# A change to a kernel

A Trainium2 kernel in Tile. Each change is traced through the code before it is run; then its result is given, and at the end why.

## The inputs

From the reference program:

~~~python
D_MODEL = 1024
BATCH = 1
SEQ = 1024
DEPTH = 1
DEC_BATCH = 1
DEC_SEQ = 32
PAST_LEN = 512
CHUNK = 64
H_A = 4
DK_A = 128
DV_A = 256
GATE_RANK = 16
GATE_TAU = 16.0
H_B = 8
HD_B = 64
BAND_CHUNKS = 8
REL_CLIP = 128
D_FF = 2816
CONV_W = 3
PLE_DIM = 256
EPS = 1e-6
QK_A = H_A * DK_A
V_A = H_A * DV_A
W_B = H_B * HD_B
REACH = BAND_CHUNKS * CHUNK
IN_SIZES = (QK_A, QK_A, V_A, V_A, GATE_RANK, W_B, W_B, W_B, D_MODEL, D_MODEL)
N_IN = sum(IN_SIZES)
kernel_name = 'hybrid_gla_chunkband_stream_step'
_drawn_inputs = setup_inputs
def setup_inputs(seed: int = 0) -> dict:
    key = jax.random.key(seed)
    ks = iter(jax.random.split(key, 32))
    nrm = lambda shape, scale: scale * jax.random.normal(next(ks), shape, jnp.float32)
    gain = lambda shape: 1.0 + nrm(shape, 0.01)
    lc = min(REACH, PAST_LEN)
    return {
        'x_prompt': nrm((BATCH, SEQ, D_MODEL), 1.0),
        'x_sample': nrm((DEC_BATCH, DEC_SEQ, D_MODEL), 1.0),
        'cache_attn_k': nrm((DEPTH, DEC_BATCH, lc, H_B, HD_B), 1.0),
        'cache_attn_v': nrm((DEPTH, DEC_BATCH, lc, H_B, HD_B), 1.0),
        'state_gla': nrm((DEPTH, DEC_BATCH, H_A, DK_A, DV_A), 1.0),
        'state_conv': nrm((DEPTH, DEC_BATCH, CONV_W - 1, D_FF), 1.0),
        'p_prompt': nrm((DEPTH, BATCH, SEQ, PLE_DIM), 1.0),
        'p_sample': nrm((DEPTH, DEC_BATCH, DEC_SEQ, PLE_DIM), 1.0),
        'g_pre_mix': gain((DEPTH, D_MODEL)),
        'w_in': nrm((DEPTH, D_MODEL, N_IN), D_MODEL ** -0.5),
        'w_a2': nrm((DEPTH, GATE_RANK, QK_A), GATE_RANK ** -0.5),
        'b_a2': nrm((DEPTH, QK_A), 0.1),
        'g_gla': gain((DEPTH, V_A)),
        'rel_bias': nrm((DEPTH, H_B, 2 * REL_CLIP + 1), 0.1),
        'w_br_a': nrm((DEPTH, V_A, D_MODEL), V_A ** -0.5),
        'w_br_b': nrm((DEPTH, W_B, D_MODEL), W_B ** -0.5),
        'w_out': nrm((DEPTH, D_MODEL, D_MODEL), D_MODEL ** -0.5),
        'g_post_mix': gain((DEPTH, D_MODEL)),
        'g_pre_ffn': gain((DEPTH, D_MODEL)),
        'w_up': nrm((DEPTH, D_MODEL, 2 * D_FF), D_MODEL ** -0.5),
        'conv_w': nrm((DEPTH, CONV_W, D_FF), CONV_W ** -0.5),
        'conv_b': nrm((DEPTH, D_FF), 0.02),
        'w_down': nrm((DEPTH, D_FF, D_MODEL), D_FF ** -0.5),
        'g_post_ffn': gain((DEPTH, D_MODEL)),
        'g_pre_ple': gain((DEPTH, D_MODEL)),
        'w_ple_gate': nrm((DEPTH, D_MODEL, D_MODEL), D_MODEL ** -0.5),
        'w_ple': nrm((DEPTH, PLE_DIM, D_MODEL), PLE_DIM ** -0.5),
        'g_post_ple': gain((DEPTH, D_MODEL)),
    }
def setup_inputs(seed=0):
    import zlib
    import numpy as np
    out = dict(_drawn_inputs(seed))
    spreads = {}
    factors = {'g_pre_mix': 3.649,
     'g_gla': 36.903,
     'rel_bias': 19.592,
     'g_post_mix': 35.787,
     'g_pre_ffn': 32.343,
     'conv_b': 21.021,
     'g_post_ffn': 196.482,
     'g_pre_ple': 193.336,
     'g_post_ple': 200.0,
     'cache_attn_k': 8.0,
     'cache_attn_v': 8.0,
     'state_conv': 4.205}
    for name, (base, spread) in spreads.items():
        noise = np.random.default_rng([zlib.crc32(name.encode()), seed]).standard_normal(out[name].shape)
        drawn = base * np.exp(spread * noise) if base else spread * noise
        out[name] = __import__('jax').numpy.asarray(drawn.astype(out[name].dtype))
    for name, factor in factors.items():
        out[name] = (out[name] * factor).astype(out[name].dtype)
    return out
~~~

## The kernel

This version passes the check below. Parts that the changes do not touch are left out, as marked.

~~~python
import contextlib
import itertools
import numpy as np
import concourse.bass as bass
import concourse.bacc as bacc
import concourse.tile as tile
from concourse import mybir
from concourse.bass_utils import run_bass_kernel_spmd
from concourse.masks import make_identity
F32 = mybir.dt.float32
F32R = mybir.dt.float32r
U8 = mybir.dt.uint8
AF = mybir.ActivationFunctionType
ALU = mybir.AluOpType
P = 128
D = 1024
KT = 8
NP = 1024
NS = 32
T = NP + NS
CHUNKS = ((0, 352), (352, 704), (704, 1056))
NC = len(CHUNKS)
# ... lines 23 to 87 left out
WS_ENG = (0, 0, 0, 0)
# ... lines 89 to 98 left out
SUM_ENG = 2
LO_ENG = 2
def emit(tc, a):
    nc = tc.nc
    ve, ac, po, pe, dma = nc.vector, nc.scalar, nc.gpsimd, nc.tensor, nc.sync
    uid = [0]
    E3 = (ve, ac, po)
# ... lines 106 to 108 left out
    def pool(name, bufs=1, side="left"):
        return tc.alloc_tile_pool(name=name, bufs=bufs, side=side, reuse_waits="tile")
    def tl(p, shape, dt=F32, tag=None, bufs=None):
        tag = tag or nm("t")
        kw = {} if bufs is None else {"bufs": bufs}
        return p.tile(list(shape), dt, name=nm(tag), tag=tag, **kw)
    psum = tc.alloc_tile_pool(name="psum", bufs=1, space=bass.MemoryType.PSUM, reuse_waits="tile")
    banks = [6, 2, 0]
    dram = tc.alloc_tile_pool(name="dram", bufs=1, space=bass.MemoryType.DRAM)
    def low(n):
        return tc.high_priority(offset=-n) if n else contextlib.nullcontext()
    def hp_if(f):
        return tc.high_priority() if f else contextlib.nullcontext()
    def repsum(spec):
        nonlocal psum
        psum.release()
        psum = tc.alloc_tile_pool(name=nm("psum"), bufs=1, space=bass.MemoryType.PSUM, reuse_waits="tile")
        banks[:] = spec
    def ps_mm():
        return tl(psum, [P, 512], tag="mm", bufs=banks[0])
    def ps_two():
        return tl(psum, [P, 2, 512], tag="two", bufs=banks[2])
    def ps_one():
        return tl(psum, [P, 512], tag="one", bufs=banks[1])
    cst = pool("cst")
    wp = pool("wp")
    ev = pool("ev0")
    evb = [4]
    def evt():
        return tl(ev, [P, T], tag="ev", bufs=evb[0])
# ... lines 139 to 144 left out
    for key, t in (("D", onesM), ("H", onesH)):
# ... lines 146 to 150 left out
    def chunk(c):
        return slice(*CHUNKS[c])
# ... lines 153 to 161 left out
    def weights(src, eng=po, parts=1):
        raw = tl(wp, [P, KT, P], tag="raw", bufs=2)
# ... lines 164 to 179 left out
        order = list(range(count))
# ... lines 181 to 188 left out
    def product(ps, hi, lo, blocks, xh, xl, first=True, last=True):
        n = len(blocks)
        for i, (b, kt) in enumerate(blocks):
            h, l = hi[b // 4][:, b % 4], lo[b // 4][:, b % 4]
            pe.matmul(ps, h, xh(kt), start=(first and i == 0), stop=False)
            pe.matmul(ps, h, xl(kt), start=False, stop=False)
            pe.matmul(ps, l, xh(kt), start=False, stop=(last and i == n - 1))
    def split_hi_lo(hi, lo, src):
        ac.activation(hi, src, AF.Copy)
        ve.tensor_tensor(lo, src, hi, op=ALU.subtract)
# ... lines 199 to 202 left out
        ps = ps_one()[:, :n]
# ... lines 204 to 217 left out
        ac.activation(y0, y0, AF.Exp, scale=-0.5)
        ve.tensor_tensor(t, y0, y0, op=ALU.mult)
        ve.scalar_tensor_tensor(t, t, -0.5, ps, op0=ALU.mult, op1=ALU.mult)
        ve.scalar_tensor_tensor(out, t, 1.5, y0, op0=ALU.add, op1=ALU.mult)
    def sum_squares(acc, i, src, eps_term, tmp, add=ve):
# ... lines 223 to 232 left out
    HT, HC = T // 2, T // 4
    one, two = slice(0, HT), slice(HT, T)
    HK = KT // 2
    up1, up2 = slice(0, HK), slice(HK, KT)
    def v2(t):
        return t.rearrange("p (j c) -> p j c", j=2)
    def ps_pair():
        return tl(psum, [P, 2, 512], tag="two", bufs=banks[2])
# ... lines 241 to 243 left out
    order = tc.manual_schedule(engines={mybir.EngineType.PE, mybir.EngineType.DVE, mybir.EngineType.Activation})
# ... lines 245 to 264 left out
    def raw_load(src, parts=1):
        raw = tl(wp, [P, KT, P], tag="raw", bufs=2)
# ... lines 267 to 270 left out
    def raw_split(raw, p=wp, eng=ve, n=KT // 2, names=("whi", "wlo"), bufs=4):
# ... lines 272 to 285 left out
    raws = [raw_load(a["w_ple"][0], 4)]
# ... lines 287 to 320 left out
        for j, ps in enumerate(ys[h.start][1]):
            ac.activation(y[:, j * HC : (j + 1) * HC], ps, AF.Ln)
        ac.activation(y, y, AF.Exp, scale=-0.5)
    def x_inverse(h):
        y, parts = ys[h.start]
        t = rs = tl(st, [P, HT], tag="rs", bufs=1)
        ve.tensor_tensor(t, y, y, op=ALU.mult)
        for j, ps in enumerate(parts):
            s = slice(j * HC, (j + 1) * HC)
            ve.scalar_tensor_tensor(t[:, s], t[:, s], -0.5, ps, op0=ALU.mult, op1=ALU.mult)
        ve.scalar_tensor_tensor(rs, t, 1.5, y, op0=ALU.add, op1=ALU.mult)
# ... lines 332 to 341 left out
    def first_split(n):
        if n < 4:
            wfirst[n] = next(raw_split(raws[n]))
            return
        h, l = [tl(dp, [P, KT, P], F32R, tag="raw2", bufs=2) for x in "hl"]
        ac.activation(h, raws[n], AF.Copy)
        ve.tensor_tensor(l, raws[n], h, op=ALU.subtract)
        wfirst[n] = [[t[:, :HK], t[:, HK:]] for t in (h, l)]
    def first_load(n):
        raws.append(raw_load(a["w_in"][(QB0, KB0, VB0)[n]]))
    parts = raw_split(raws[0], n=2)
# ... lines 353 to 375 left out
    zs, evac = {}, None
    for g, (n, c) in enumerate(PLE):
        s = chunk(c)
        hi, lo = wple[n // 4]
        ps = ps_mm()[:, : s.stop - s.start]
# ... lines 381 to 383 left out
        def evac(n=n, c=c, s=s, ps=ps):
            if c == 0:
                zs[n] = tl(st, [P, T], tag="z", bufs=1) if n % 5 == 1 else evt()
            ac.activation(zs[n][:, s], ps, AF.Copy)
            if c == NC - 1:
                ac.dma_start(d_pl[n], zs[n])
# ... lines 390 to 404 left out
        for j, ps in enumerate(pss):
# ... lines 406 to 416 left out
        for j, ps in enumerate(pss):
# ... lines 418 to 420 left out
    N = {(0, 0): [lambda: x_low(one, 3), alr_weights, lambda: x_square(two, 3)], (0, 2): [lambda: x_add(two, 2), lambda: first_split(3)],
# ... lines 422 to 497 left out
    d_gb = tl(dram, [8, P, T], tag="d_gb")
    repsum((0, 0, 4))
    dq = pool("dq")
    def in_strassen(n1, n2, f, d1, d2, gain=None):
        raw = early.pop("raw", None)
# ... lines 503 to 506 left out
        a11, a12, a21, a22 = raw[0][:, up1], raw[0][:, up2], raw[1][:, up1], raw[1][:, up2]
# ... lines 508 to 530 left out
        p1 = v2(tl(dq, [P, HT], tag="p1", bufs=1))
        q = v2(tl(dq, [P, HT], tag="c22", bufs=1))
        X = ps_pair()
# ... lines 534 to 540 left out
        s1 = plus(a21, a22, ALU.add)
        s2 = plus(s1, a11, ALU.subtract)
# ... lines 543 to 545 left out
        ve.tensor_tensor(c12, p1, Y_, op=ALU.add)
# ... lines 547 to 549 left out
        ve.tensor_tensor(q, p1, Z_, op=ALU.add)
# ... lines 551 to 553 left out
        s3 = plus(a11, a21, ALU.subtract)
        mul(Y, weight(s3), "t3", False, True)
        ve.tensor_tensor(c22, q, Y_, op=ALU.add)
        s4 = plus(a12, s2, ALU.subtract)
        mul(Z, weight(s4), "b22", False, True)
        ve.tensor_tensor(c12, c12, Z_, op=ALU.add)
# ... lines 560 to 564 left out
        ve.tensor_tensor(c21, p1, Y_, op=ALU.add)
# ... lines 566 to 579 left out
    ev = pool("ev")
    evb[0] = 6
# ... lines 582 to 591 left out
    def to_tile(t, eng=0, scale=1.0):
# ... lines 593 to 598 left out
    d_tb = tl(dram, [8, P, T], tag="d_tb")
# ... lines 600 to 605 left out
    B, HA, X, R, S = {}, {}, {}, {}, {}
    def blocks(t, m):
        return t.rearrange("p (n s) -> p n s", s=2 * m)
    def mover(box, i, scale=1.0, done=None):
        def evac(ps, s):
            d = box()
            if s.start == 0:
                d[i] = evt()
            ac.activation(d[i][:, s], ps, AF.Copy, scale=scale)
            if s.stop == T and done:
                done(d[i])
        return evac
# ... lines 618 to 622 left out
    def band_tiles(hp):
        box = lambda: B.setdefault(hp, {})
        return [(KB0 + hp, mover(box, "k", 1.0, keep_rows(a["o_kp"], a["o_ks"], hp))), (QB0 + hp, mover(box, "q", 0.125)),
                (VB0 + hp, mover(box, "v", 1.0, keep_rows(a["o_vp"], a["o_vs"], hp)))]
    def head_tiles(h):
        def rows_by_chunk(i, scale):
            def evac(ps, s):
                g, a = HA[h], s.start
                while a < s.stop:
                    n, o = divmod(a, P if i else 256)
                    of = lambda b: ps[:, a - s.start : b - s.start]
                    if a >= NP:
                        b = s.stop
                        ac.activation(g["ps"][:, NS * i : NS * i + NS], of(b), AF.Copy, scale=scale)
                    else:
                        b = min(s.stop, (n + 1) * (P if i else 256))
                        d = g["pc"][:, n // 2, 448 - n % 2 * P + o :] if i else g["pc"][:, n, o:]
                        ac.activation(d[:, : b - a], of(b), AF.Copy, scale=scale)
                    a = b
            return evac
        def store(i):
            return lambda t: dma.dma_start(d_kq[i], t)
        box, scale = lambda: HA.setdefault(h, {}), float(P ** -0.5)
# ... lines 646 to 654 left out
    tiles = gate_tiles[:1] + [t for hp in (1, 2, 3) for t in band_tiles(hp)] + head_tiles(0) + gate_tiles[1:2]
    tiles += [t for h in (1, 2, 3) for t in head_tiles(h)] + gate_tiles[2:]
    tiles += [(n2, None) for n2 in range(3)]
    OB, GB = {}, {}
    FIRST = len(tiles) - 3
    units = [(i, c) for i in range(FIRST) for c in range(NC)]
    units += [(FIRST + n, c) for n, c in ((0, 0), (1, 0), (0, 1), (1, 1), (0, 2), (1, 2))]
    fill = {"raw": {}, "w": {}, "at": 0, "load": 0, "split": 0, "now": None, "done": []}
    def load_tile():
        i = fill["load"]
        if i < len(tiles):
            fill["raw"][i] = tl(wp, [P, KT, P], tag="raw", bufs=2)
            dma.dma_start(fill["raw"][i], a["w_in" if i < FIRST else "w_br_b"][tiles[i][0]])
            fill["load"] += 1
    def split_tile():
        i = fill["split"]
        if i < fill["load"]:
            for half in range(2):
                split_half(half)
    def split_half(half):
        i = fill["split"]
        if i < fill["load"]:
            raw = fill["raw"][i][:, up2 if half else up1]
            h, l = [tl(wp, [P, HK, P], F32R, tag=t, bufs=4) for t in ("whi", "wlo")]
            split_hi_lo(h, l, raw)
            for ws, t in zip(fill["w"].setdefault(i, ([], [])), (h, l)):
                ws.append(t)
# ... lines 682 to 691 stand in the diff
            ve.tensor_tensor(GB[n][:, s], ps, GB[n][:, s], op=ALU.mult)
            if last:
                dma.dma_start(d_tb[n], GB[n])
        return evac
    def unit_parts(i, c):
        hi, lo = fill["w"][i]
        s = chunk(c)
        if i < FIRST:
            jobs = [(KT, 0, xh, xl, lambda ps: tiles[i][1](ps, s))]
        else:
            jobs = [(KT // 2, n, OB["h"], OB["l"], times_gate(2 * tiles[i][0] + n, s, c == NC - 1)) for n in range(2)]
        at = 0
        for cnt, n, h, l, evac in jobs:
            ps = (ps_one if (i, c, n) == (FIRST + 1, NC - 1, 0) else ps_mm)()[:, : s.stop - s.start]
            for k in range(cnt):
# ... lines 707 to 711 left out
                at += 1
                if k == cnt - 1:
                    fill["done"].append(lambda ps=ps, evac=evac: evac(ps))
                if at % 3 == 0:
                    yield
        yield
    def piece():
        if fill["now"] is None:
            if fill["at"] == len(units):
                return
            fill["now"] = unit_parts(*units[fill["at"]]), 0
        parts, n = fill["now"]
        next(parts)
        fill["now"] = (parts, n + 1) if n < 2 else None
        if n == 0:
            i, c = units[fill["at"]]
# ... lines 728 to 731 left out
        if n == 2:
            fill["at"] += 1
# ... lines 734 to 737 left out
    def band_constants():
        raw = tl(bp, [P, 640], tag="s", bufs=3)[:80, :512]
        mf = tl(bp, [P, 7, 64], tag="mf")
        po.memset(raw, 0.0)
# ... lines 742 to 746 left out
        for c in range(2):
            for l in range(7):
                yield
                m = 1 << l
                po.memset(mf[:, l], 1.0)
                v = mf[:, l].rearrange("p (n m) -> p n m", m=m)
                pat = [[-2 * m, 64 // m], [0, m]]
                po.affine_select(out=v, in_=v, pattern=pat, compare_op=ALU.is_ge, fill=0.0, base=(c - 1) * m, channel_multiplier=1)
                pat = [[2 * m, 64 // m], [0, m]]
                po.affine_select(out=v, in_=v, pattern=pat, compare_op=ALU.is_ge, fill=0.0, base=(2 - c) * m - 1, channel_multiplier=-1)
# ... lines 757 to 759 left out
    def band_loads(hp):
        d = B.setdefault(hp, {})
# ... lines 762 to 765 left out
    def prepare(g):
        hp, hd = divmod(g, 2)
        d = B[hp]
        r = slice(64 * hd, 64 * hd + 64)
# ... lines 770 to 779 left out
        parts = [(slice(0, HT), d["k"][:, one]), (slice(HT, T), d["k"][:, two]), (slice(T, T + 512), d["kc"])]
# ... lines 781 to 799 left out
        ps = ps_one()
        for j in range(8):
            pe.transpose(ps[:, 64 * j : 64 * j + 64], d["v"][r, j * P : (j + 1) * P], ident[r, r])
        src = ps.rearrange("p (j f) -> p j f", f=64)
# ... lines 804 to 807 left out
        ps = ps_one()
# ... lines 809 to 815 left out
    def band_head(hp, hd):
# ... lines 817 to 837 left out
        def transposed(parts, nq, out):
# ... lines 839 to 841 left out
            tv = tp[: parts[0][2], : len(parts) * nq].rearrange("p (b q) -> p b q", q=nq)
# ... lines 843 to 848 left out
        def pair(t):
            use = [range(max(0, 2 * t + j - 4), 2 * t + j + 1) for j in range(2)]
            both = [k for k in use[0] if k in use[1]]
            full = len(use[1]) == 5
            at = {(k, j): 2 * i + j for i, k in enumerate(both) for j in range(2)}
# ... lines 854 to 857 left out
            def first(j):
# ... lines 859 to 869 left out
            def third():
                vs = d[hd][3]
                ps = ps_one()
                work = [(k, 0, 2) for k in both] + [(k, j, j + 1) for j in range(2) for k in use[j] if k not in both]
# ... lines 874 to 880 left out
        def sample():
            got = {}
            def first():
# ... lines 884 to 900 left out
    d_wa = tl(dram, [HK, P, 4, HK * P], tag="d_wa")
    def branch_quarter(i, j, m):
        return a["w_br_a"][4 * i + m, :, HK * j : HK * j + HK].rearrange("p k c -> p (k c)")
# ... lines 904 to 921 left out
        ps = ps_one()
# ... lines 923 to 928 left out
    def decays(h):
# ... lines 930 to 942 left out
        ac.activation(ua, ua, AF.Exp, scale=-1.0)
        yield
        ac.activation(ua, ua, AF.Ln, bias=1.0)
# ... lines 946 to 962 left out
        to, of = [t.rearrange("p (s c j) -> p s c j", c=2, j=P) for t in (both[:, 1, :NP], b[:, :NP])]
# ... lines 964 to 970 left out
        bo, ps = blocks(both[:, 1], 1), g["ps"]
        of = g["pc"][:, :, 320:576].rearrange("p s (c j e) -> p s c j e", c=2, e=2)[..., 1]
        to = bass.AP(of.tensor, g["pc"].offset + 256, [of.ap[0], of.ap[1], [320, 2], [1, 64]])
# ... lines 974 to 983 left out
    order = tc.manual_schedule(engines={mybir.EngineType.PE, mybir.EngineType.DVE, mybir.EngineType.Activation})
# ... lines 985 to 1061 left out
        ps = ps_one()
# ... lines 1063 to 1084 left out
    def exponentials(u, ls):
        g, h, s, t0, nt = seg(u)
        x = X[u]
        for l in ls:
# ... lines 1089 to 1094 left out
            if l == 6:
                for o in range(0, 256, 64):
                    later, n = o // 64 % 2, (t0 + o) // P
# ... lines 1098 to 1113 left out
                    ve.tensor_tensor(x[:, 6:8, 256:nt], x[:, 6:8, 256:nt], g["ps"][:, : 2 * NS].rearrange("p (a j) -> p a j", a=2), op=ALU.mult)
# ... lines 1115 to 1139 left out
    def level_products(u, between):
# ... lines 1141 to 1146 left out
        def to(i, l, w):
# ... lines 1148 to 1163 left out
        ps = ps_one()[:, :P]
# ... lines 1165 to 1180 left out
    def score_copies(u, ls):
        r = R[u]
        sc = r["sc"] = scores[0]
        for l in ls:
# ... lines 1185 to 1192 left out
            to = bass.AP(sc.tensor, sc.offset, [sc.ap[0], [P + m, 2], [2 * m, 64 // m], [1, m]])
# ... lines 1194 to 1223 left out
        ps = r["o"] = ps_one()
# ... lines 1225 to 1249 left out
    def parts_of(u):
        r, nt = R[u], seg(u)[4]
        parts = [(P, i, r["o"][:, 256 * i : 256 * i + 256]) for i in range(2)]
        return parts + ([(NS, 2, r["us"][:NS, 256:512])] if nt > 256 else [])
    def squares_a(u):
        r = R[u]
        parts = parts_of(u)
# ... lines 1257 to 1260 left out
        for w, i, ps in parts:
# ... lines 1262 to 1269 left out
        ac.activation(y, y, AF.Exp, scale=-0.5)
        v, rs = r["sums"][:, :n], tl(gp, [P, 3], tag="rs", bufs=2)[:, :n]
        ve.scalar_tensor_tensor(v, y, -0.5, v, op0=ALU.mult, op1=ALU.mult)
        ve.tensor_tensor(v, v, y, op=ALU.mult)
        ve.scalar_tensor_tensor(rs, v, 1.5, y, op0=ALU.add, op1=ALU.mult)
# ... lines 1275 to 1277 left out
        for w, i, ps in parts_of(u):
# ... lines 1279 to 1281 left out
        ps = r["ot"] = ps_one()
# ... lines 1283 to 1307 left out
        po.dma_start(d_ws[i, m], y[m], accum_op=ALU.add)
    head(0)
    pc, of = HA[0]["pc"], d_kq[:, :, :NP].rearrange("i p (s j) -> i p s j", s=4)
# ... lines 1311 to 1357 left out
    for u in range(16):
# ... lines 1359 to 1372 left out
        if s == 3:
            next(chain, None)
        def states():
# ... lines 1376 to 1380 left out
            if s == 3:
                next(chain, None)
# ... lines 1383 to 1409 left out
        if s == 3:
            next(chain, None)
# ... lines 1412 to 1426 left out
        if u >= 12:
            next(rows_times, None)
        flush()
        n = (5, 4, 2, 0)[s]
        steps_of(lambda: next(chain, None), n - n // 2)
        piece()
        if s < 2 and h:
            turn_values(h, 4 + 4 * s)
        steps_of(lambda: next(chain, None), n // 2)
        piece()
        if u == 14:
            while fill["at"] < 3 * FIRST:
                piece()
                flush()
            xp.release()
            key_copies(15)
# ... lines 1443 to 1449 stand in the diff
            gate_rows(1)
        roots(u)
        if u < 14 and fill["at"] + (fill["now"] or (0, 0))[1] / 3 < need[u]:
            piece()
        if u == 13:
            next(rows_times, None)
            gate_rows(0)
    flush()
    piece()
    flush()
    piece()
    flush()
    output_copies(15)
    output_turns(15)
    results(15)
    while fill["at"] < len(units):
        if fill["at"] == len(units) - 1 and fill["now"] is None:
# ... lines 1467 to 1495 stand in the diff
            for k in range(HK):
                dma.dma_start(raw_row(k), d_oa[k])
# ... lines 1498 to 1661 stand in the diff
    repsum((3, 1, 2))
    d_x1 = tl(dram, [8, P, T], tag="d_x1")
    d_hn = tl(dram, [8, P, T], tag="d_hn")
    hh, hl = mh, ml
    zp = pool("zp")
    wo = pool("wo")
    def split_into(p, src, n, eng=ve):
        raw = tl(wp, [P, KT, P], tag="raw", bufs=2)
        dma.dma_start(raw, src)
        hi, lo = [], []
        for b in (slice(0, KT // 2), slice(KT // 2, KT)):
            hi.append(tl(p, [P, KT // 2, P], F32R, tag="ahi", bufs=n))
            lo.append(tl(p, [P, KT // 2, P], F32R, tag="alo", bufs=n))
            ac.activation(hi[-1], raw[:, b], AF.Copy)
            eng.tensor_tensor(lo[-1], raw[:, b], hi[-1], op=ALU.subtract)
# ... lines 1677 to 1682 left out
        ac.activation(y, y, AF.Exp, scale=-0.5)
        ve.tensor_tensor(t, y, y, op=ALU.mult)
        ve.scalar_tensor_tensor(t, t, -0.5, ps, op0=ALU.mult, op1=ALU.mult)
        ve.scalar_tensor_tensor(out, t, 1.5, y, op0=ALU.add, op1=ALU.mult)
    def squares(tmp, acc, i, src, later=False):
        if i == 0:
            ac.activation(acc, src, AF.Square)
            return None
        sq = tl(tmp, [P, 2, CW], tag="sq", bufs=2 if tmp is zp else 1)
        ac.activation(sq, src, AF.Square)
# ... lines 1693 to 1697 left out
        if later:
# ... lines 1699 to 1703 left out
    def norm_steps(tmp, c, z, acc, g, resid, keep, g_next, dst, spill=None, used=(CW,) * 4):
        s = chunk(c)
# ... lines 1706 to 1721 left out
        def load(i):
            res.append(tl(tmp, [P, 2, CW], tag="res", bufs=nres))
# ... lines 1724 to 1730 left out
        for i in range(nres):
            load(i)
# ... lines 1733 to 1738 left out
        for i in range(KT // 2):
# ... lines 1740 to 1743 left out
            if len(res) < KT // 2:
                load(len(res))
            po.dma_start(both(keep, i), zs[i])
# ... lines 1747 to 1759 left out
        for i in range(KT // 2):
            times(i, g_next, rstd(s))
            if spill is not None:
                po.dma_start(both(spill, i), zs[i])
            n = used[i]
            if n:
                ac.activation(dst(i)[0][:, :, :n], zs[i][:, :, :n], AF.Copy)
            if i:
                low_half(i - 1)
# ... lines 1769 to 1776 stand in the diff
        for i in range(count):
            next(norm, None)
    def out_weights(n):
        if n < KT:
            wout[n] = weights(a["w_out"][n], ve) if n < 2 else split_into(wo, a["w_out"][n], 12)
    upraw, wup = {}, {}
    def up_load(i):
        if i < len(AHEAD):
            if i % 5 < 2:
                upraw[i] = tl(wp, [P, KT, P], tag="raw", bufs=2)
# ... lines 1787 to 1789 left out
    def up_split(i, p):
        if i < len(AHEAD):
            h, l = [tl(wp, [P, HK, P], F32R, tag=t, bufs=4) for t in ("whi", "wlo")]
            split_hi_lo(h, l, upraw[i][:, p * HK : p * HK + HK])
            wup[i, p] = h, l
    out_weights(0)
    out_weights(1)
    for c in range(NC):
        s = chunk(c)
        z = tl(zp, [P, KT, CW], tag="z", bufs=2)
        acc = tl(zp, [P, 2, CW], tag="accz", bufs=1)
        for n in range(KT):
            hi, lo = wout[n]
            ps = ps_mm()
# ... lines 1804 to 1811 stand in the diff
                up_load(n - 3)
            if c == NC - 1 and n in (4, 5):
                up_split(n - 4, 0)
                up_split(n - 4, 1)
            if n % 2 == 0:
                sq = acc if n == 0 else tl(zp, [P, 2, CW], tag="sq", bufs=2)
            ac.activation(sq[:, n % 2], ps[:, :CW], AF.Square)
            ac.activation(z[:, n], ps[:, :CW], AF.Copy, scale=col(G_POST_MIX + n))
            if n == 3:
                ve.scalar_tensor_tensor(acc, sq, 4 * EPS, acc, op0=ALU.add, op1=ALU.add)
            elif n % 2 and n > 1:
# ... lines 1823 to 1826 left out
        norm = norm_steps(zp, c, z, acc, None, a["x"], d_x1, G_PRE_FFN,
                          lambda i, s=s: [t[:, 2 * i : 2 * i + 2, s] for t in (hh, hl)], d_hn,
                          (min(CW, max(0, HT - s.start)),) * 2 + (CW,) * 2)
        if c < NC - 1:
            next(norm)
# ... lines 1832 to 1835 left out
    wo.release()
    d_b = tl(dram, [7, HD, P, T // 2], tag="d_b")
    fp = pool("fp", side="right")
    GW = 2 + NP + 2 + NS
    def up_buffers(f):
        gx = tl(fp, [P, GW], tag="gx", bufs=3)
        av = tl(fp, [P, T], tag="av", bufs=3)
        po.memset(gx[:, 0:2], 0.0)
        po.tensor_copy(gx[:, NP + 2 : NP + 4], convst[:, f])
# ... lines 1845 to 1848 left out
    def activate_steps(f, gx, av):
# ... lines 1850 to 1856 left out
        po.tensor_copy(convo[:, f, 0:2], gx[:, NP : NP + 2])
        po.tensor_copy(convo[:, f, 2:4], gx[:, GW - 2 : GW])
# ... lines 1859 to 1862 left out
        for o, g, neg in ((slice(0, HT), slice(0, HT), not top), (slice(HT, NP), slice(HT, NP), top), (slice(NP, T), slice(NP + 2, None), top)):
# ... lines 1864 to 1868 left out
        def to(x, q, **kw):
            o = d_b[q, k].rearrange("q p t -> p q t")
            po.dma_start(o, x if len(x.shape) == 3 else x.unsqueeze(1).to_broadcast([P, o.shape[1], HT]), **kw)
        both, sm = av.rearrange("p (q t) -> p q t", q=2), gc[:, :HT] if f == FT - 1 else tl(sw, [P, HT], tag="sm", bufs=1)
        ve.tensor_tensor(sm, av[:, one], av[:, two], op=ALU.add)
        if top:
            to(both, slice(0, 5, 4))
            to(sm, slice(1, 4))
        else:
            to(both, slice(5, 7))
            to(av[:, two], slice(2, 5, 2), accum_op=ALU.add)
            to(sm, slice(3, 4), accum_op=ALU.add)
    d_e = tl(dram, [len(AHEAD), P, T], tag="d_e")
    XS = {}
    def quarter_sums():
        XS["b11"] = [t[:, up1, one] for t in (hh, hl)]
        XS["b21"] = [t[:, up2, one] for t in (hh, hl)]
        XS["b22"] = [t[:, up2, two] for t in (hh, hl)]
        XS["t4"] = [t[:, up1, two] for t in (hh, hl)]
        XS["t3"] = [tl(sr, [P, HK, HT], F32R, tag="t3" + x) for x in "hl"]
        for n in ("t1", "t2"):
            XS[n] = [tl(sp, [P, HK, HT], F32R, tag=n + x, bufs=1) for x in "hl"]
        of = (("t4", HK, one), ("t1", 0, one), ("t3", 0, two), ("t2", HK, two))
# ... lines 1892 to 1904 left out
        for k in range(HK):
            b11, b22, b12, b21 = [XS[f"t{n}"][1].bitcast(F32)[:, k] for n in range(1, 5)]
            t = dict(zip(("t1", "t3", "t2"), p1_tiles(2) + [tl(sw, [P, HT], tag="c22", bufs=1)]), t4=tl(sw, [P, HT], tag="ws", bufs=3))
# ... lines 1908 to 1921 left out
    def ahead_product(X, i, p, js=(0, 1)):
        h, l = wup[i, p]
        xh_, xl_ = [t[:, p * HK : p * HK + HK] for t in (hh, hl)]
# ... lines 1925 to 1930 left out
    def ahead_out(X, av, p, js=(0, 1)):
# ... lines 1932 to 1936 left out
    def up_ahead():
        X, av, done, at = {}, {}, [], [0]
# ... lines 1939 to 1941 left out
        def step(i, p, js, after=()):
# ... lines 1943 to 1983 left out
    def up_strassen(f):
        raw = [tl(wp, [P, KT, P], tag="raw", bufs=2), sw_raw()[:, : KT * P].rearrange("p (k c) -> p k c", c=P)]
        for r, n in zip(raw, (f, FT + f)):
            dma.dma_start(r, a["w_up"][n])
        a11, a12, a21, a22 = raw[0][:, up1], raw[0][:, up2], raw[1][:, up1], raw[1][:, up2]
# ... lines 1989 to 2011 left out
        p1 = v2(p1_tiles(1)[0])
# ... lines 2013 to 2021 left out
        if not ahead:
            X = ps_pair()
# ... lines 2024 to 2026 left out
        s1 = plus(a21, a22, ALU.add, WS_ENG[0])
        s2 = plus(s1, a11, ALU.subtract, WS_ENG[1])
        if f == FT - 1:
# ... lines 2030 to 2035 left out
            s3 = plus(a11, a21, ALU.subtract, WS_ENG[2])
# ... lines 2037 to 2039 left out
            V, U = ps_pair(), ps_pair()
            V_, U_ = V[:, :, :HC], U[:, :, :HC]
            W = ps_pair()
# ... lines 2043 to 2060 left out
        ve.tensor_tensor(c12, p1, Y_, op=ALU.add)
# ... lines 2062 to 2066 left out
        ve.tensor_tensor(q, p1, Z_, op=ALU.add)
# ... lines 2068 to 2070 left out
        s3 = plus(a11, a21, ALU.subtract, WS_ENG[2])
# ... lines 2072 to 2075 left out
        ve.tensor_tensor(c12, c12, Z_, op=ALU.add)
        mul(Y, weight(a22, WL_ENG[6]), "t4", False, True)
        ve.tensor_tensor(c21, p1, Y_, op=ALU.add)
# ... lines 2079 to 2089 left out
    sx = pool("sx", side="right")
# ... lines 2091 to 2097 left out
    WSRC = (quarter_of(0, 0), d_ws[1], d_ws[2], quarter_of(1, 1), quarter_of(0, 1), d_ws[0], d_ws[3])
# ... lines 2099 to 2102 left out
    order = tc.manual_schedule(engines={mybir.EngineType.PE, mybir.EngineType.DVE, mybir.EngineType.Activation, mybir.EngineType.SP})
    order.__enter__()
    raws, rows = {}, {}
# ... lines 2106 to 2121 left out
    def row_split(p, i):
# ... lines 2123 to 2125 left out
        at = (6 * p + i) % 9
# ... lines 2127 to 2129 left out
    def gate_ahead(n):
        raw = []
        def load():
# ... lines 2133 to 2140 left out
    wraw, wsp = {}, {}
    def w_load(u):
        if u < NU:
            src = WSRC[u // 4][u % 4].rearrange("p (k c) -> p k c", c=P)
# ... lines 2145 to 2164 left out
    X = {}
    z = None
    def down_out(p, m):
        ps = X[m][:, :, :HC]
# ... lines 2169 to 2177 left out
    def square_sum(acc, i, src, later=False):
# ... lines 2179 to 2197 left out
        ve.tensor_tensor(l, acc, h, op=ALU.subtract)
        return h, l
    def spare_sums(ms, h, l):
        W = 132
# ... lines 2202 to 2216 left out
    def inverse(out, parts, load=True):
# ... lines 2218 to 2223 left out
        for ps, s in parts:
            ac.activation(like(y, ps, s), ps, AF.Ln)
        ac.activation(y, y, AF.Exp, scale=-0.5)
# ... lines 2227 to 2274 left out
        parts = spare_sums((2, 3), h, l)
# ... lines 2276 to 2282 left out
        parts = spare_sums((2, 3), h, l)
# ... lines 2284 to 2292 left out
        parts = own_sums(h, l)
# ... lines 2294 to 2307 left out
        hl = yield from head(0)
# ... lines 2309 to 2314 left out
        hl = yield from more
# ... lines 2316 to 2344 left out
        src = d_gate[n].rearrange("p (x k c) -> p x k c", x=2, c=P)
# ... lines 2346 to 2465 left out
    ag, sums = {}, {}
    def last_total(c):
        sums[c] = total(ag[c])
    def last_sum(c):
        sums[c] = own_sums(*sums[c])
# ... lines 2471 to 2474 left out
        sums[c] = rs
# ... lines 2476 to 2492 left out
        ve.tensor_tensor(zz, t, g, op=ALU.mult)
# ... lines 2494 to 2500 left out
        ve.tensor_tensor(zz, t, g, op=ALU.mult)
# ... lines 2502 to 2532 left out
    after, vs = None, []
    tg = {}
    parts = [(0, n, j) for n in range(KT) for j in range(2)] + [(c, n, 0) for c in (1, 2) for n in range(KT)]
# ... lines 2536 to 2680 left out
~~~

## The check

Each version is built for the chip and then run in the instruction-level simulator with its race detector on. The run must end, and the outputs must be finite and agree with the reference within bounds. A version can fail by a data race, a semaphore race, a deadlock, NaN or inf, wrong values, a read of memory that it has not written, or a refusal by the build. The simulator fills memory that was never written with NaN and refuses most reads of bytes that still belong to an earlier tile. Tile gives a tile its slot at its first write; tiles of one tag take their slots in the order in which the code first writes them, while other ready work may be reordered; a deadlock over slots is found when the kernel is built. The race detector takes semaphore waits and drains, with what follows from them, as order. Queue order serves between TensorE's matmuls and transposes, except in the row-tile case below; on another engine it does not order a compute instruction's write after an earlier compute instruction's read, whatever the distance. It also counts as data races, when nothing orders them, two engines on one PSUM bank and 32-partition quadrant, reads included; two matmuls from different row tiles of one tiling mode into one bank and quadrant; and two Pool instructions in which different Q7 cores both read or both write the same 16 partitions, the cores being counted from each operand's start partition. A wait on an engine's compute instruction covers its earlier compute instructions. Most reads of SBUF or PSUM bytes last written under another tensor's name are refused, padding included.

## Change 1, to the kernel above

~~~diff
--- before.py
+++ after.py
@@ -682,10 +682,10 @@
             if half:
                 fill["raw"].pop(i)
                 fill["split"] += 1
-    bg = None
+    eb = None
     def gate_rows(n2):
         for n in (2 * n2, 2 * n2 + 1):
-            GB[n] = tl(bg, [P, T], tag=f"gb{n}") if n2 else evt()
+            GB[n] = tl(eb, [P, T], tag="ev", bufs=4) if n2 else evt()
             dma.dma_start(GB[n], d_gb[n])
     def times_gate(n, s, last):
         def evac(ps):
@@ -1443,7 +1443,7 @@
             bo = pool("bo", side="right")
             for x in "hl":
                 OB[x] = tl(bo, [P, 4, T], F32R, tag="b" + x)
-            bg = pool("bg", side="right")
+            eb = pool("eb", side="right")
             branch_split(0)
             split_tile()
             load_tile()
@@ -1467,29 +1467,39 @@
             split_tile()
         piece()
         flush()
-    order.__exit__(None, None, None)
     repsum((3, 1, 2))
     gp.release()
     gc.release()
-    bg.release()
+    ev.release()
+    ev = eb
+    evb[0] = 4
     gb = {n: evt() for n in (4, 5, 6)}
-    eb = pool("ev1", side="right")
     sx = pool("sx", side="right")
     op = pool("op", side="right")
     oa = {kt: [tl(op, [P, T], F32R, tag=f"oa{kt}{x}") for x in "hl"] for kt in (4, 5, 6, 7, 0, 1, 2, 3)}
-    def term(p, n):
-        XO[n] = [[tl(p, [P, HT], F32R, tag=f"{n}{k}{x}") for x in "hl"] for k in range(HK)]
     XO = {n: [[t[:, h] for t in oa[r + k]] for k in range(HK)] for n, r, h in (("b11", 0, one), ("b21", HK, one), ("b22", HK, two), ("t4", 0, two))}
     def raw_row(k):
         return oa[k][1].bitcast(F32)
     def split_both(n, k, t):
         split_hi_lo(*XO[n][k], t)
-    def branch_half(t, eng=ve):
-        h, l = [tl(wp, [P, HK, P], F32R, tag=x, bufs=4) for x in ("whi", "wlo")]
-        with tc.high_priority():
-            ac.activation(h, t, AF.Copy)
-            eng.tensor_tensor(l, t, h, op=ALU.subtract)
-        return h, l
+    wsp = {}
+    def branch_half(key, t, eng=po):
+        h, l = wsp[key] = [tl(wp, [P, HK, P], F32R, tag=x, bufs=4) for x in ("whi", "wlo")]
+        ac.activation(h, t, AF.Copy)
+        eng.tensor_tensor(l, t, h, op=ALU.subtract)
+    raws, order_w = {}, []
+    def weight_of(n, m):
+        if n == "b":
+            return a["w_br_b"][3, :, HK * (m % 2) : HK * (m % 2) + HK].rearrange("p k c -> p (k c)")
+        if n[0] == "a":
+            return branch_quarter(int(n[1]) - 1, int(n[2]) - 1, m)
+        return d_wa[m, :, int(n[1])]
+    def weights_load(i):
+        if i < len(order_w) and order_w[i] not in raws:
+            raw = tl(wp, [P, KT, P], tag="raw", bufs=2)
+            for j, u in enumerate(order_w[i : i + 2]):
+                raws[u] = raw[:, HK * j : HK * j + HK]
+                dma.dma_start(raws[u].rearrange("p k c -> p (k c)"), weight_of(*u))
     for n in (4, 5, 6):
         dma.dma_start(gb[n], d_gb[n])
         if n == 4:
@@ -1498,164 +1508,184 @@
     for r in (two, one):
         for k in range(HK):
             dma.dma_start(raw_row(HK + k)[:, r], d_oa[HK + k, :, r])
-    def branch_b(n):
-        if n < 6:
-            h, l = [t[n % 2] for t in FB]
-        else:
-            raw = tl(wp, [P, KT, P], tag="raw", bufs=2)
-            dma.dma_start(raw[:, :HK], a["w_br_b"][3, :, HK * (n % 2) : HK * (n % 2) + HK])
-            h, l = branch_half(raw[:, :HK])
-        g = gb[n]
-        for c in range(NC):
-            s = chunk(c)
-            ps = (BK[1 + c % 2][:, 0] if BK else ps_mm())[:, : s.stop - s.start]
-            product(ps, [h], [l], [(k, k) for k in range(HK)], lambda k: OB["h"][:, k, s], lambda k: OB["l"][:, k, s])
-            with tc.high_priority():
-                ve.tensor_tensor(g[:, s], ps, g[:, s], op=ALU.mult)
-                if BK:
-                    last_row(c, g[:, s])
-        if not BK:
-            dma.dma_start(d_tb[n], g)
+    def branch_b(n, c):
+        h, l = [t[n % 2] for t in FB] if n < 6 else wsp["b", n]
+        s = chunk(c)
+        ps = (BK[1 + c % 2][:, 0] if BK else ps_mm())[:, : s.stop - s.start]
+        product(ps, [h], [l], [(k, k) for k in range(HK)], lambda k: OB["h"][:, k, s], lambda k: OB["l"][:, k, s])
+        def evac():
+            g = gb[n]
+            ve.tensor_tensor(g[:, s], ps, g[:, s], op=ALU.mult)
+            if n == KT - 1:
+                ve.tensor_tensor(g[:, s], g[:, s], pairs_[HK - 1].g[1][:, s], op=ALU.add)
+                split_hi_lo(mh[:, n, s], ml[:, n, s], g[:, s])
+            elif c == NC - 1:
+                dma.dma_start(d_tb[n], g)
+        return evac
     sums = {}
     BK = None
     FB = fill["w"].pop(FIRST + 2)
-    for n in (4, 5, 6):
-        branch_b(n)
-    ev.release()
-    ev = eb
-    evb[0] = 4
-    tr = pool("tr")
-    for n in ("t3", "t2", "t1"):
-        term(tr, n)
-    def first_sums(k):
+    def first_sum(k):
         r = raw_row(k)
         sums[k] = tl(sx, [P, HT], tag="n", bufs=4)
-        E3[SUM_ENG].tensor_tensor(sums[k], r[:, one], r[:, two], op=ALU.subtract)
-        split_both("b11", k, r[:, one])
-    def second_sums(k):
+        po.tensor_tensor(sums[k], r[:, one], r[:, two], op=ALU.subtract)
+    def first_split(k):
+        split_both("b11", k, raw_row(k)[:, one])
+    def t1_split(k):
         split_both("t1", k, sums[k])
+    def t2_split(k):
         ve.scalar_tensor_tensor(sums[k], sums[k], -1.0, raw_row(HK + k)[:, two], op0=ALU.mult, op1=ALU.subtract)
         split_both("t2", k, sums[k])
-    def third_sums(k):
-        r1, r2 = raw_row(k), raw_row(HK + k)
-        t = tl(sx, [P, HT], tag="t", bufs=1)
-        E3[SUM_ENG].tensor_tensor(t, r2[:, two], r1[:, two], op=ALU.subtract)
-        split_both("b22", k, r2[:, two])
-        split_both("t3", k, t)
-    def fourth_sums(k):
-        r2 = raw_row(HK + k)
-        ve.scalar_tensor_tensor(sums[k], sums[k], -1.0, r2[:, one], op0=ALU.mult, op1=ALU.subtract)
-        split_both("b21", k, r2[:, one])
+    thirds = {}
+    def third_sum(k):
+        t = thirds[k] = tl(sx, [P, HT], tag="t", bufs=1)
+        po.tensor_tensor(t, raw_row(HK + k)[:, two], raw_row(k)[:, two], op=ALU.subtract)
+    def b22_split(k):
+        split_both("b22", k, raw_row(HK + k)[:, two])
+    def t3_split(k):
+        split_both("t3", k, thirds[k])
+    def t4_sum(k):
+        ve.scalar_tensor_tensor(sums[k], sums[k], -1.0, raw_row(HK + k)[:, one], op0=ALU.mult, op1=ALU.subtract)
+    def b21_split(k):
+        split_both("b21", k, raw_row(HK + k)[:, one])
+    def t4_split(k):
         split_both("t4", k, sums[k])
-    for f in (first_sums, second_sums, third_sums, fourth_sums):
-        for k in range(HK):
-            f(k)
-    repsum((0, 0, 4))
-    BK = [ps_pair() for i in range(4)]
-    def branch_raws(m):
-        w = {}
-        for names, src in ((("a11", "a12"), a["w_br_a"][m]), (("s0", "s1"), d_wa[m, :, 0:2]), (("s3", "s2"), d_wa[m, :, 2:4]), (("a22",), a["w_br_a"][HK + m, :, up2])):
-            raw = tl(wp, [P, KT, P], tag="raw", bufs=2)
-            n = len(names)
-            dma.dma_start(raw[:, : HK * n].rearrange("p (i k) c -> p i (k c)", i=n) if n > 1 and names[0] != "a11" else raw[:, : HK * n], src)
-            for i in range(n):
-                w[names[i]] = raw[:, HK * i : HK * i + HK]
-                yield w
-    def branch_product(X, w, n, first, last):
-        h, l = branch_half(w, E3[LO_ENG])
-        for j in range(2):
-            s = slice(j * HC, (j + 1) * HC)
-            for k in range(HK):
-                xh_, xl_ = [t[:, s] for t in XO[n][k]]
-                o = X[:, j, :HC]
-                pe.matmul(o, h[:, k], xh_, start=(first and k == 0), stop=False, skip_group_check=True)
-                pe.matmul(o, h[:, k], xl_, start=False, stop=False, skip_group_check=True)
-                pe.matmul(o, l[:, k], xh_, start=False, stop=(last and k == HK - 1), skip_group_check=True)
     def half_tile():
         return tl(sx, [P, HT], tag="n", bufs=4)
     class Pair:
         pass
-    def pair_start(m):
-        q = Pair()
+    pairs_ = {}
+    def pair_load(m):
+        q = pairs_[m] = Pair()
         q.m, q.x, q.v, q.w = m, BK[0 if m % 2 else 3], BK[2], BK[1]
-        q.raw = {}
-        q.load = branch_raws(m)
         q.g = [evt() for i in range(2)]
+        q.parts = [t[:, h] for t in (evt(), evt()) for h in (one, two)] if m == 0 else []
         for i in range(2):
             dma.dma_start(q.g[i], d_ga[m + HK * i])
+    def pair_gate(m):
+        q = pairs_[m]
+        for i in range(2):
             if m + HK * i >= GA_DENSE:
                 ac.activation(q.g[i], q.g[i], AF.Sigmoid)
-        branch_product(q.x, pair_raw(q, "a11"), "b11", True, False)
-        q.p1 = half_tile()
-        ac.activation(v2(q.p1), q.x[:, :, :HC], AF.Copy)
-        return q
-    def pair_raw(q, n):
-        while n not in q.raw:
-            q.raw = next(q.load)
-        return q.raw[n]
     def gated_part(q, i, h, x, sign):
         o = v2(q.g[i][:, h])
         if sign < 0:
             ve.scalar_tensor_tensor(o, x, -1.0, o, op0=ALU.mult, op1=ALU.mult)
         else:
             ve.tensor_tensor(o, x, o, op=ALU.mult)
-    def pair_rest(q, after):
+    def add_row(q, i):
+        po.dma_start(d_tb[q.m + HK * i], q.g[i], accum_op=ALU.add)
+    BRANCH = {"a11": ("b11", "x", True, False), "s0": ("t1", "v", True, False), "s1": ("t2", "x", False, False), "s3": ("b22", "v", False, True),
+              "s2": ("t3", "x", False, False), "a12": ("b21", "w", True, True), "a22": ("t4", "x", False, True)}
+    def branch_a(m, n):
+        q = pairs_[m]
+        b, to, first, last = BRANCH[n][0], getattr(q, BRANCH[n][1]), *BRANCH[n][2:]
+        h, l = wsp.pop((n, m))
+        for j in range(2):
+            s = slice(j * HC, (j + 1) * HC)
+            for k in range(HK):
+                xh_, xl_ = [t[:, s] for t in XO[b][k]]
+                o = to[:, j, :HC]
+                pe.matmul(o, h[:, k], xh_, start=(first and k == 0), stop=False, skip_group_check=True)
+                pe.matmul(o, h[:, k], xl_, start=False, stop=False, skip_group_check=True)
+                pe.matmul(o, l[:, k], xh_, start=False, stop=(last and k == HK - 1), skip_group_check=True)
         X, V, W = [t[:, :, :HC] for t in (q.x, q.v, q.w)]
-        branch_product(q.v, pair_raw(q, "s0"), "t1", True, False)
-        v0 = half_tile()
-        ac.activation(v2(v0), V, AF.Copy)
-        branch_product(q.x, pair_raw(q, "s1"), "t2", False, False)
-        s1 = half_tile()
-        ac.activation(v2(s1), X, AF.Copy)
-        branch_product(q.v, pair_raw(q, "s3"), "b22", False, True)
-        ve.tensor_tensor(v2(s1), V, v2(s1), op=ALU.add)
-        gated_part(q, 0, two, v2(s1), 1)
-        branch_product(q.x, pair_raw(q, "s2"), "t3", False, False)
-        ve.tensor_tensor(v2(v0), X, v2(v0), op=ALU.add)
-        gated_part(q, 1, two, v2(v0), -1)
-        branch_product(q.w, pair_raw(q, "a12"), "b21", True, True)
-        ve.tensor_tensor(v2(q.p1), W, v2(q.p1), op=ALU.add)
-        gated_part(q, 0, one, v2(q.p1), 1)
-        if q.m == HK - 1:
-            add_row(q, 0)
-        later = after()
-        branch_product(q.x, pair_raw(q, "a22"), "t4", False, True)
-        gated_part(q, 1, one, X, -1)
-        if q.m < HK - 1:
-            for i in range(2):
-                add_row(q, i)
-        return later
-    def add_row(q, i):
-        n = q.m + HK * i
-        po.dma_start(d_tb[n], q.g[i], accum_op=ALU.add)
-    q = pair_start(0)
-    for m in range(HK):
-        after = (lambda: pair_start(m + 1)) if m + 1 < HK else (lambda: None)
-        following = pair_rest(q, after)
-        if m + 1 < HK:
-            q = following
-    tr.release()
-    op.release()
-    mp = pool("mp")
-    ml = tl(mp, [P, KT, T], F32R, tag="ml")
-    mh = tl(mp, [P, KT, T], F32R, tag="mh")
+        def evac():
+            if n in ("a11", "s0", "s1"):
+                t = q.parts.pop(0) if q.parts else half_tile()
+                setattr(q, n, t)
+                ac.activation(v2(t), V if n == "s0" else X, AF.Copy)
+            elif n == "s3":
+                ve.tensor_tensor(v2(q.s1), V, v2(q.s1), op=ALU.add)
+                gated_part(q, 0, two, v2(q.s1), 1)
+            elif n == "s2":
+                ve.tensor_tensor(v2(q.s0), X, v2(q.s0), op=ALU.add)
+                gated_part(q, 1, two, v2(q.s0), -1)
+            elif n == "a12":
+                ve.tensor_tensor(v2(q.a11), W, v2(q.a11), op=ALU.add)
+                gated_part(q, 0, one, v2(q.a11), 1)
+                if m < HK - 1:
+                    add_row(q, 0)
+            else:
+                gated_part(q, 1, one, X, -1)
+                if m < HK - 1:
+                    add_row(q, 1)
+        return evac
     MIX = (0, 4, 1, 5, 2, 6, 3, 7)
-    def mix_load(k):
-        dma.dma_start(ml[:, k].bitcast(F32), d_tb[k])
+    def mix_load(c):
+        for k in MIX[:-2]:
+            dma.dma_start(ml[:, k, chunk(c)].bitcast(F32), d_tb[k, :, chunk(c)])
     def mix_split(k, c):
         s = chunk(c)
         split_hi_lo(mh[:, k, s], ml[:, k, s], ml[:, k, s].bitcast(F32))
-    def last_row(c, t):
+    def mix_last(c):
         s = chunk(c)
-        ve.tensor_tensor(t, t, q.g[1][:, s], op=ALU.add)
-        split_hi_lo(mh[:, KT - 1, s], ml[:, KT - 1, s], t)
-    gb[KT - 1] = evt()
-    dma.dma_start(gb[KT - 1], d_gb[KT - 1])
-    for k in MIX[:-1]:
-        mix_load(k)
-    branch_b(KT - 1)
-    for k in MIX[:-1]:
-        mix_split(k, 0)
+        g = pairs_[HK - 1].g[0][:, s]
+        ve.tensor_tensor(g, g, tv[:, s], op=ALU.add)
+        split_hi_lo(mh[:, HK - 1, s], ml[:, HK - 1, s], g)
+    def terms():
+        tr = pool("tr")
+        for n in ("t1", "t2", "t3"):
+            XO[n] = [[tl(tr, [P, HT], F32R, tag=f"{n}{k}{x}") for x in "hl"] for k in range(HK)]
+        return tr
+    NAMES = tuple(BRANCH)
+    seq = [("b", n, c) for n in (4, 5, 6) for c in range(NC)] + [("a11", 0)]
+    for m in range(HK):
+        seq += [(n, m) for n in NAMES[1:6]] + [("a11", m + 1)] * (m + 1 < HK) + [("a22", m)]
+    seq += [("b", KT - 1, c) for c in range(NC)]
+    use = {("b", 6): 6, ("b", KT - 1): len(seq) - 3} | {u: i for i, u in enumerate(seq) if u[0] != "b"}
+    order_w[:] = sorted(use, key=use.get)
+    at = {}
+    for u in order_w:
+        at.setdefault(use[u] - 2, []).append(u)
+    def split_weights(u):
+        i = order_w.index(u)
+        if i % 2 == 0:
+            weights_load(i + 2)
+        branch_half(u, raws.pop(u))
+    weights_load(0)
+    work = {0: [(first_sum, 0), (first_sum, 1), (first_split, 0)], 1: [(first_sum, 2), (first_split, 1)], 2: [(first_sum, 3), (first_split, 2)], 3: [(first_split, 3)],
+            4: [(t1_split, 0)], 5: [(t1_split, 1), (t1_split, 2)], 6: [(t1_split, 3)], 7: [(t2_split, 0), (third_sum, 0)], 8: [(t2_split, 1)],
+            9: [(t2_split, 2), (t2_split, 3)], 10: [(b22_split, 0), (b22_split, 1), (t3_split, 0), (third_sum, 1), (b22_split, 2), (b22_split, 3)],
+            11: [(t3_split, 1), (third_sum, 2), (t3_split, 2), (third_sum, 3), (t3_split, 3)], 12: [(t4_sum, 0), (b21_split, 0), (t4_sum, 1), (b21_split, 1)],
+            13: [(t4_sum, 2), (b21_split, 2), (t4_sum, 3), (b21_split, 3)], 14: [(t4_split, 0)], 15: [(t4_split, 1), (t4_split, 2), (t4_split, 3)]}
+    tr = mp = None
+    N = len(seq)
+    for i, u in enumerate(seq):
+        if i == 4:
+            tr = terms()
+        if i == 9:
+            repsum((0, 0, 4))
+            BK = [ps_pair() for x in range(4)]
+            pair_load(0)
+        evac = branch_b(*u[1:]) if u[0] == "b" else branch_a(u[1], u[0])
+        if u[0] == "s0":
+            if u[1] + 1 < HK:
+                pair_load(u[1] + 1)
+            else:
+                gb[KT - 1], tv = evt(), evt()
+                dma.dma_start(gb[KT - 1], d_gb[KT - 1])
+                dma.dma_start(tv, d_tb[HK - 1])
+        if u == ("a22", HK - 1):
+            tr.release()
+            op.release()
+            mp = pool("mp")
+            ml = tl(mp, [P, KT, T], F32R, tag="ml")
+            mh = tl(mp, [P, KT, T], F32R, tag="mh")
+            for c in range(NC):
+                mix_load(c)
+        for w in at.get(i, ()):
+            split_weights(w)
+        for f, x in work.get(i, ()):
+            f(x)
+        if u[0] == "s2":
+            pair_gate(u[1])
+        evac()
+        if i >= N - 4:
+            for k in ((0, 4), (1, 5), (2, 6), ())[i - N + 4]:
+                mix_split(k, 0)
+    for c in range(NC):
+        mix_last(c)
     sx.release()
     ev.release()
     bo.release()
@@ -1769,8 +1799,6 @@
             yield
         low_half(i)
         yield
-    order = tc.manual_schedule(engines={mybir.EngineType.PE, mybir.EngineType.DVE, mybir.EngineType.Activation})
-    order.__enter__()
     wout = {}
     norm = None
     def norm_part(count):
@@ -1804,8 +1832,8 @@
             product(ps[:, :CW], hi, lo, [(k, k) for k in MIX], lambda k: mh[:, k, s], lambda k: ml[:, k, s])
             if c == 0:
                 out_weights(n + 2)
-                for k in MIX[:-1][2 * (n % 4) : 2 * (n % 4) + 2]:
-                    mix_split(k, 1 + n // 4)
+                for k in MIX[2 * ((n - 1) % 3) : 2 * ((n - 1) % 3) + 2] if 0 < n < 7 else ():
+                    mix_split(k, 1 + (n - 1) // 3)
             else:
                 norm_part(OUT_STEPS[c - 1][n])
             if c == NC - 1 and n in (3, 4):
~~~

### Trace

1. The diff, hunk by hunk.
   - `bg` becomes `eb`. GB[2] and GB[3] move to tag "ev" with `bufs=4`.
   - At u == 14, `eb = pool("eb", side="right")` replaces `bg`.
   - The early `order.__exit__` goes. `ev.release()` moves up and `ev = eb`. `branch_half` stores into `wsp` (tags "whi"/"wlo", 4 slots) with its low part on Pool. `weight_of` and `weights_load` fetch two half tiles into one "raw" slot.
   - `branch_b` handles one chunk and returns its evacuation. The four `*_sums` functions are broken into single steps. `Pair` work becomes `pair_load`, `pair_gate` and `branch_a`.
   - A list `seq` of 40 units, with tables `at` and `work`, drives everything. `tr`, `op` and `mp` change hands inside that loop.
   - The `manual_schedule` entry ahead of `wout = {}` goes. The mix splits in the output loop are reindexed.

2. Pools and gate rows. The right side is stacked `bo`, `eb`, `sx`, `op`; the left side releases `gp`, `gc`, `ev`, then takes `tr` and later `mp`. Releases are in stack order. "ev" has 4 slots: GB[2], GB[3], gb4 and gb5 fill them, and gb6 takes the slot of GB[2] once `dma.dma_start(d_tb[n], GB[n])` is done, which needs nothing later. `eb` takes 4 × 4224 bytes where two tiles took 8448. The total at u == 14 cannot be formed from the printed lines.

3. The unit list. i = 0..8 are b4, b5, b6 by chunk; 9 is a11 of pair 0; 10..14 are s0, s1, s3, s2, a12; 15 is a11 of pair 1; 16 is a22 of pair 0. Pair 1 runs from 17, pair 2 from 24, pair 3 is 31..36, and b7 is 37..39. N = 40.

4. PSUM. Does a bank change owner with a value inside? `repsum((0, 0, 4))` comes at i = 9, after the evacuation of unit 8 was written. Four two-bank tiles fill 8 banks. a11 starts `q.x`, s1, s2 and a22 add to it without start; s0 starts `q.v` and s3 adds; a12 starts and ends `q.w`. a11 of pair 1 goes to `BK[0]` while pair 0 is in `BK[3]`. The groups are kept apart, and each copy is emitted before the next adding matmul.

5. Weight slots. `order_w` has 30 entries. An entry of even index loads the next pair into the second "raw" slot before splitting from the first. Splits come two units ahead, so at most three "whi"/"wlo" pairs are needed at unit i. FB's two pairs end with unit 5; b6 is split at 4, a11 at 7. Four slots suffice.

6. "n" slots. The four `sums` live until `t4_split` at 14 and 15. Pair 0 uses `q.parts` from "ev" instead, and the first `half_tile()` comes in the evacuation of unit 15, after `work[15]`. At "ev", pair 0 holds four tiles (two `g`, two `parts`); pair 1's `g` take the slots of the parts, free after units 12 and 14, well before `pair_gate(1)` at 20. No cycle appears.

7. In-place operands. `raw_row(k)` is `oa[k][1].bitcast(F32)`, so the raw values lie in the low tile. `XO["b22"][k]` is the `two` half of both tiles of `oa[HK + k]`. `split_both("b22", k, raw_row(HK + k)[:, two])` therefore ends in `ve.tensor_tensor(lo, src, hi, op=ALU.subtract)` with `lo` and `src` the same bytes: after it, they hold the residue only. The question is whether every reader of the raw half comes earlier.
   - k = 0: `third_sum(0)` stands in `work[7]`, `b22_split(0)` in `work[10]`. Right.
   - k = 1: `work[10]` reads `(b22_split, 0), (b22_split, 1), (t3_split, 0), (third_sum, 1)`. `third_sum(1)` executes `po.tensor_tensor(t, raw_row(HK + k)[:, two], raw_row(k)[:, two], op=ALU.subtract)` on `oa[5][1]`, after `b22_split(1)` has replaced that half by its residue.
   - k = 2: `b22_split(2)` is in `work[10]`; `third_sum(2)` is in `work[11]`. Again too late.
   - k = 3: `third_sum(3)` in `work[11]`, behind `b22_split(3)` in `work[10]`.

   Tile orders accesses in written order, so the Pool read waits for the DVE write and gets the residue. The removed `third_sums` formed `t` first and split b22 afterwards.

8. Does anything restore it? `t3_split` puts `thirds[k]` into `XO["t3"]`, and unit s2 multiplies by it. For k = 1, 2, 3, `t` is lo(b22) − b12 instead of b22 − b12, an error of the size of b22 itself on three of the four contraction blocks. The result goes through `gated_part(q, 1, two, ...)` into half the columns of rows 4 to 7. Nothing corrects it.

9. The other raw halves. `first_sum(k)` precedes `first_split(k)` for every k (units 0 to 3). `t2_split` reads `raw_row(HK + k)[:, two]` at 7 to 9, before `work[10]`. `t4_sum(k)` precedes `b21_split(k)` in 12 and 13, and `third_sum` reads `raw_row(k)[:, two]` before `t4_split`. These are sound.

10. The names of the quarters. The old pair was `(("s3", "s2"), d_wa[m, :, 2:4])`, with `w["s3"]` the first half: index 2 for s3, index 3 for s2. The new `return d_wa[m, :, int(n[1])]` gives s3 index 3 and s2 index 2. The writers of `d_wa` are in lines left out and the diff does not touch them, while BRANCH still pairs s3 with b22 and s2 with t3. By the printed lines the two weights are exchanged, a second source of wrong numbers.

11. The mix. `mix_load` covers rows 0, 4, 1, 5, 2, 6; row 3 comes from `mix_last` with `tv`, row 7 from `branch_b`. The splits of chunk 0 fall at i = 36, 37, 38, those of chunks 1 and 2 at n = 1..6. All rows are written before use, so no NaN arises here.

12. Forecast. No race, slot cycle or unwritten read showed. The space at u == 14 is the open point. The late `third_sum` is certain on every schedule, as written order fixes it; step 10 adds to it. All values are finite, so the comparison with the reference is what should fail.

Verdict before the run: it gives wrong values (chance of passing: 3 in 100).

### Result

The version deadlocked.

~~~text
DeadlockException: Deadlock detected!
Tile ev_1694_10669 (needed by I-10671, InstDMACopy from kernel.py::1564) is waiting for a slot of tag 'ev' of pool 'eb' (bufs=4); all of that tag's slots are held by ev_1687_10603, ev_1688_10604, ev_1689_10605, ev_1693_10668.
Tile raw_1708_10831 (needed by I-10832, InstDMACopy from kernel.py::1502) is waiting for a slot of tag 'raw' of pool 'wp' (bufs=2); all of that tag's slots are held by raw_1695_10672, raw_1703_10755.
If the tiles on a line above must be live at the same time, raise bufs= for their tag or give some of them another tag.
  line 2693, in kernel: with tile.TileContext(nc, schedule_with_timeline_sim=True) as tc:
~~~

## Trying a fix

The "ev" line names pair 0's `g` tiles (1687, 1688), its first part (1689) and pair 1's `g[0]` (1693); 1694 is pair 1's `g[1]`. Slots go at first write. `pair_load(1)` stands at unit 10, but the second part (1690) is first written by s1's copy at unit 11, behind both. 1694 waits for 1689, read until unit 14, behind that copy on the manually ordered engines. The "raw" wait of 1708 follows: the splits of 1695 stand at units 12 and 13. Loading at s3 puts 1690 first. Steps 7 and 10 hold, so each `third_sum` is moved ahead of its `b22_split` and the indices are restored. `pair_gate` at s2 likewise likely follows s3's multiply too late for rows below 4.

~~~diff
--- before.py
+++ after.py
@@ -1494,5 +1494,5 @@
         if n[0] == "a":
             return branch_quarter(int(n[1]) - 1, int(n[2]) - 1, m)
-        return d_wa[m, :, int(n[1])]
+        return d_wa[m, :, ("s0", "s1", "s3", "s2").index(n)]
     def weights_load(i):
         if i < len(order_w) and order_w[i] not in raws:
@@ -1647,6 +1647,6 @@
     work = {0: [(first_sum, 0), (first_sum, 1), (first_split, 0)], 1: [(first_sum, 2), (first_split, 1)], 2: [(first_sum, 3), (first_split, 2)], 3: [(first_split, 3)],
             4: [(t1_split, 0)], 5: [(t1_split, 1), (t1_split, 2)], 6: [(t1_split, 3)], 7: [(t2_split, 0), (third_sum, 0)], 8: [(t2_split, 1)],
-            9: [(t2_split, 2), (t2_split, 3)], 10: [(b22_split, 0), (b22_split, 1), (t3_split, 0), (third_sum, 1), (b22_split, 2), (b22_split, 3)],
-            11: [(t3_split, 1), (third_sum, 2), (t3_split, 2), (third_sum, 3), (t3_split, 3)], 12: [(t4_sum, 0), (b21_split, 0), (t4_sum, 1), (b21_split, 1)],
+            9: [(t2_split, 2), (t2_split, 3)], 10: [(b22_split, 0), (t3_split, 0), (third_sum, 1), (b22_split, 1), (t3_split, 1), (third_sum, 2), (b22_split, 2)],
+            11: [(t3_split, 2), (third_sum, 3), (b22_split, 3), (t3_split, 3)], 12: [(t4_sum, 0), (b21_split, 0), (t4_sum, 1), (b21_split, 1)],
             13: [(t4_sum, 2), (b21_split, 2), (t4_sum, 3), (b21_split, 3)], 14: [(t4_split, 0)], 15: [(t4_split, 1), (t4_split, 2), (t4_split, 3)]}
     tr = mp = None
@@ -1660,5 +1660,5 @@
             pair_load(0)
         evac = branch_b(*u[1:]) if u[0] == "b" else branch_a(u[1], u[0])
-        if u[0] == "s0":
+        if u[0] == "s3":
             if u[1] + 1 < HK:
                 pair_load(u[1] + 1)
@@ -1679,5 +1679,5 @@
         for f, x in work.get(i, ()):
             f(x)
-        if u[0] == "s2":
+        if u[0] == "s3":
             pair_gate(u[1])
         evac()
~~~

Pair 0 now writes its four "ev" tiles by unit 11. Pair 1's gates take the parts' slots after units 12 and 14, before their first use at unit 19; later pairs and row 7 find slots free as well. The one "t" slot still alternates write and split, and b22 is complete before unit 12. No space is added. What remains is a wrong value or race through left-out lines that the deadlock hid. Chance of passing: 72 in 100.

The patched version passed the check.

The pass confirms that the build orders and the values agree; the patched version was not run on a chip. It cures the cycle. It places the loads for pairs 1 to 3 and for row 7 two units later in the code, though only the load placed within pair 0 needed that. "each `third_sum` is moved" is wrong: `third_sum(0)` already stood ahead. The `pair_gate` move guesses at `GA_DENSE`, whose value is left out. No run tested it, the index or the `work` lines alone.

## Why change 1 failed

The rule that decides, from the check's slot text, is that tiles of one tag get slots in the order of their first writes. A tile must therefore not wait for a slot whose release needs a tile of the same tag that is first written later. Before the change the copies went to `half_tile()` in `sx`, and during the pairs "ev" held only `q.g`, so no copy queued behind a gate load.

On a chip. The build stops while the instructions are being ordered, so no program exists and nothing reaches a chip.

The trace in hindsight. Step 6 went wrong: "pair 1's `g` take the slots of the parts, free after units 12 and 14". It counted the second parts tile as holding a slot from `pair_load(0)`, and never placed that tile's first write against `pair_load(1)`'s DMAs. `if u[0] == "s0"`, the order of `NAMES` and `q.parts.pop(0)` showed it. Step 12's "No race, slot cycle or unwritten read showed" inherits the error. Step 6 also measured against `pair_gate(1)` at 20, but pair 1's `g[0]` is first used by s3's multiply at unit 19. The trace did not notice that `pair_gate` at s2 applies the sigmoid to `g[0]` after that multiply for any row below 4 that is at or above `GA_DENSE`; whether there is such a row rests on a left-out line.

Steps 7 and 10 read real faults that the build never reached: `third_sum` after `b22_split` for k = 1, 2, 3, and the s3/s2 exchange in `d_wa[m, :, int(n[1])]`. That either alone fails the comparison was not run. Step 8 understates the reach of the first: the product of s2 stays in `q.x`, to which a22 adds and which `gated_part(q, 1, one, X, -1)` reads, so both column halves of rows 4 to 7 would take the error, not half the columns. The patched version has neither fault. Ranking wrong values first was mistaken, since a build deadlock is met earlier.

To carry over. When a change moves a first write or puts more tiles under a shared Tile tag, list that tag's tiles by first write, not by `evt()` call, and check at each write past `bufs` that the slot it needs can be freed without a tile of that tag first written later.
